# A change to a kernel

A Trainium2 kernel in raw Bass. Each change is traced through the code before it is run; then its result is given, and at the end why.

## The inputs

From the reference program:

~~~python
D_MODEL = 1024
BATCH = 1
SEQ = 256
DEPTH = 1
DEC_BATCH = 1
DEC_SEQ = 2048
PAST_LEN = 128
MIX_POOL = D_MODEL // 4
MIX_LRU = D_MODEL // 2
MIX_CONV = D_MODEL // 4
MIX_WIDTH = MIX_POOL + MIX_LRU + MIX_CONV
IN_COLS = MIX_POOL + 2 * MIX_LRU + 2 * MIX_CONV
POOL_WINDOWS = (2, 4, 8, 16)
POOL_GROUPS = len(POOL_WINDOWS)
POOL_GROUP_WIDTH = MIX_POOL // POOL_GROUPS
LRU_HEADS = 8
LRU_HEAD_DIM = MIX_LRU // LRU_HEADS
LRU_CONV_WIDTH = 4
RG_C = 8.0
CONV_WIDTH = 31
CONV_GROUPS = 4
N_EXPERTS = 16
CAPACITY_FACTOR = 2
D_FF_EXPERT = 11 * D_MODEL // 8
RMS_EPS = 1e-6
GN_EPS = 1e-5
kernel_name = 'hybrid_pool_rglru_conformer_ec_encoder'
~~~

The reference program's inputs, by name, type and shape:

~~~text
x_prompt: float32 [1, 256, 1024]
x_sample: float32 [1, 2048, 1024]
norm1_g: float32 [1, 1024]
w_in: float32 [1, 1024, 1792]
pool_w: float32 [1, 4, 64, 64]
pool_scale: float32 [1, 256]
lru_conv_w: float32 [1, 4, 512]
lru_conv_b: float32 [1, 512]
lru_wa: float32 [1, 2, 8, 64, 64]
lru_ba: float32 [1, 2, 512]
lru_wx: float32 [1, 2, 8, 64, 64]
lru_bx: float32 [1, 2, 512]
lru_lambda: float32 [1, 2, 512]
conv_dw_w: float32 [1, 31, 256]
conv_dw_b: float32 [1, 256]
conv_gn_g: float32 [1, 256]
conv_gn_b: float32 [1, 256]
conv_pw_w: float32 [1, 256, 256]
conv_pw_b: float32 [1, 256]
w_out: float32 [1, 1024, 1024]
norm2_g: float32 [1, 1024]
router_w: float32 [1, 1024, 16]
exp_w_gate: float32 [1, 16, 1024, 1408]
exp_w_up: float32 [1, 16, 1024, 1408]
exp_w_down: float32 [1, 16, 1408, 1024]
final_g: float32 [1024]
~~~

## The kernel

This version passes the check below. Parts that the changes do not touch are left out, as marked.

~~~python
from contextlib import ExitStack
import concourse.bass as bass
from concourse import mybir
F32 = mybir.dt.float32
F32R = mybir.dt.float32r
BF16 = mybir.dt.bfloat16
I32 = mybir.dt.int32
ALU = mybir.AluOpType
ACT = mybir.ActivationFunctionType
AX = mybir.AxisListType
P = 128
D = 1024
KD = D // P
SAMPLE, PROMPT = 2048, 256
T = SAMPLE + PROMPT
NT = T // P
ST = SAMPLE // P
PTL = PROMPT // P
E = 16
FF = 11 * D // 8
KF = FF // P
CAP_S = 2 * SAMPLE // E
CAP_P = 2 * PROMPT // E
SLOTS = CAP_S + CAP_P
PITCH = 320
BLK = 32
NB = SLOTS // BLK
NLRU = 4
RMS_EPS = 1e-6
GN_EPS = 1e-5
PAD = 16
ROW = PAD + SAMPLE + PAD + PROMPT + PAD
LO, HI = PAD, ROW - PAD
SEQ = [(PAD, SAMPLE), (PAD + SAMPLE + PAD, PROMPT)]
SEG = [(512 * s, PAD + 512 * s, 512) for s in range(SAMPLE // 512)] + [(SAMPLE, SEQ[1][0], PROMPT)]
NS = len(SEG)
C_IDENT, C_MEAN, C_TRI, C_ONES, C_SAME, C_IOTA = 0, 128, 256, 384, 512, 640
C_ID = 896
C_EDGE = C_ID + 2 * NT
C_INVW = C_EDGE + 32
C_CAP = C_INVW + 2
C_PART = C_CAP + 2 * E
C_N = C_PART + 2
# ... lines 44 to 46 left out
V_GNB = V_GNG + 2
V_PWB = V_GNB + 2
V_PSC = V_PWB + 2
# ... lines 50 to 55 stand in the diff
PER_SLOT = CHUNKS // RAW
PARTS = P // CAP_P
QD = D // PARTS
# ... lines 59 to 61 left out
def wait(eng, sem, value):
    if isinstance(value, int) and value <= 0:
        return
    eng.wait_ge(sem, value)
def apart(eng, passed):
    eng.sem_inc(passed, 1)
class Steps:
    def __init__(self, eng, sem):
        self.eng, self.sem, self.base, self.n = eng, sem, 0, 0
    def done(self, ins):
        ins.then_inc(self.sem, 1)
        self.n += 1
    def wait(self):
        self.eng.wait_ge(self.sem, self.base + self.n)
    def link(self, ins):
        self.done(ins)
        self.wait()
# ... lines 79 to 84 left out
def encoder_layer(nc, x, consts, vecs, norm1_g, w_in, pool_w, lru_wa, lru_wx, conv_pw_w, w_out,
                  norm2_g, router_w, w_gate, w_up, w_down, final_g, y):
    ctx = ExitStack()
    with ctx:
        sem_of = lambda name: ctx.enter_context(nc.semaphore(name))
        base = -(-nc.sbuf_base // 64) * 64
        limit = nc.sbuf_usable_end
        class Region:
            def __init__(self, at):
                self.at = at
            def take(self, name, shape, dt):
                size = 2 if dt == BF16 else 4
                for n in shape[1:]:
                    size *= n
                t = nc.alloc_sbuf_tensor_at(name, shape, dt, offset=self.at)
                self.at = -(-(self.at + size) // 32) * 32
                assert self.at <= limit, (name, self.at, limit)
                return t
        keep = Region(base)
        cst = keep.take("cst", [P, C_N], F32)
# ... lines 105 to 127 left out
        w_ring_at = lower.at
# ... lines 129 to 132 left out
        rows_at = lower.at
        rows = lower.take("rows", [P, 12, ROW], F32)
# ... lines 135 to 162 left out
        pos_hi = late.take("pos_hi", [P, NT], F32)
        pos_lo = late.take("pos_lo", [P, NT], F32)
# ... lines 165 to 180 stand in the diff
        s5 = Region(keep.at)
        w_h = s5.take("w_h", [P, SPLIT, KF * P], F32R)
        w_l = s5.take("w_l", [P, SPLIT, KF * P], F32R)
        x_h = s5.take("x_h", [P, KD, PITCH], F32R)
        x_l = s5.take("x_l", [P, KD, PITCH], F32R)
        h_h = s5.take("h_h", [P, KF, PITCH], F32R)
        h_l = s5.take("h_l", [P, KF, PITCH], F32R)
# ... lines 188 to 206 left out
        ps = ctx.enter_context(nc.psum_tensor("ps", [P, 8, 512], F32))
        mixed = nc.dram_tensor("mixed", [D, T], F32, kind="Internal").ap()
        resid = nc.dram_tensor("resid", [T, D], F32, kind="Internal").ap()
# ... lines 210 to 212 left out
        def turned(ap, first=0, count=KD):
# ... lines 214 to 232 left out
        rows_zeroed = sem_of("rows_zeroed")
        w_ld = [sem_of(f"w_ld{p}") for p in range(2)]
        seg_full, seg_out = sem_of("seg_full"), sem_of("seg_out")
# ... lines 236 to 240 left out
        pooled = sem_of("pooled")
        mix_st = [sem_of(f"mix_st{i}") for i in range(5)]
        u_conv = sem_of("u_conv")
        bd_hi, bd_lo, u_hi, u_lo = (sem_of(n) for n in ("bd_hi", "bd_lo", "u_hi", "u_lo"))
        gate_t, lru_nb, lru_s, lru_i = (sem_of(n) for n in ("gate_t", "lru_nb", "lru_s", "lru_i"))
        ge_arg, ge_sig, ge_out = (sem_of(n) for n in ("ge_arg", "ge_sig", "ge_out"))
# ... lines 247 to 252 stand in the diff
            sem_of(n) for n in ("mi_hi", "mi_lo", "out_full", "resid_r", "s3_sd", "s3_hr", "s3_tr",
                                "s3_eva", "s3_evd", "rt_full", "logit_r"))
# ... lines 255 to 273 left out
        PER_L = 6
        FIRST_W = [10, 12, 11, 13, 0, 1, 2, 6]
        FIRST_G = [G_A0, G_G0, G_A1, G_G1, G_P0, G_P1, G_U, G_GT]
        x_rows = lambda t: x[bass.ds(t * P, P), :]
        def wo_in(k):
            if k % 4 < 2:
                return w_ring[:, k % 4, :, :].rearrange("p k n -> p (k n)")
            return rows[:, 7, (k % 4 - 2) * D:(k % 4 - 1) * D]
# ... lines 282 to 284 left out
        def over_tiles(e, body, step=None, per=0):
# ... lines 286 to 296 left out
        def ring_tiles(e, body, step=None, per=0):
# ... lines 298 to 308 left out
        def _(sp_eng):
# ... lines 310 to 348 left out
            def store_row(src, tile, s):
                for (c0, n), t0 in zip(SEQ, (0, SAMPLE)):
                    e.dma_start(mixed[bass.ds(tile * P, P), t0:t0 + n], rows[:, src, c0:c0 + n]
                                ).then_inc(mix_st[s], 16)
            e.wait_ge(seg_out, NS * (G_PM0 + 1))
            store_row(10, 0, 0)
            e.wait_ge(seg_out, NS * (G_PM1 + 1))
            store_row(11, 1, 1)
            e.wait_ge(seg_out, NS * (G_PW0 + 1))
            store_row(2, 6, 2)
            e.wait_ge(seg_out, NS * (G_PW1 + 1))
            store_row(4, 7, 3)
            with e.Fori(0, NLRU - 1) as l:
                for n, c in ((0, 3 + l), (1, 7 + l)):
                    e.wait_ge(seg_full, NS * (G_LOOP + PER_L * l - 1 + n))
                    apart(e, passed)
                    e.dma_start(w_ring[:, n, :, :], w_tile(c)).then_inc(w_ld[n], 16)
                e.wait_ge(seg_full, NS * (G_LOOP + PER_L * l + 4))
                apart(e, passed)
                bd_load(l + 1)
# ... lines 369 to 395 stand in the diff
                e.dma_start(resid[bass.ds(t * P, P), :], s3_r[:, p, :]).then_inc(resid_st[p], 16)
            def tokens_store(t, p):
                e.wait_ge(s3_hr, t + 1)
                apart(e, passed)
                e.dma_start(tokens[bass.ds(t * P, P), :], s3_h[:, p, :]).then_inc(tok_st[p], 16)
            def chunk_src(ex, n):
                if n < 2 * KF:
                    w = (w_gate, w_up)[n % 2][bass.ds(ex, 1), :, (n // 2) * P:(n // 2 + 1) * P]
                    return w.rearrange("a (k p) n -> p (a k) n", p=P)
                w = w_down[bass.ds(ex, 1), :, (n - 2 * KF) * P:(n - 2 * KF + 1) * P]
                return w.rearrange("a (k p) n -> p (a k) n", p=P)
            def chunk_load(ex, n):
                k = KD if n < 2 * KF else KF
# ... lines 409 to 414 stand in the diff
                            gain_of(norm2_g)[q, :, :].partition_broadcast(P)).then_inc(gain_b_ld, 16)
                for h in range(2):
                    for r in range(4):
                        at = 512 * h + P * r + BLK * q
                        e.dma_start(router[BLK * r:BLK * r + BLK, 2 * q + h, :], router_w[at:at + BLK, :]
# ... lines 420 to 470 left out
        def _(pool):
# ... lines 472 to 475 left out
            for c in (0, PAD + SAMPLE, ROW - PAD):
                e.memset(rows[:, 0:9, c:c + PAD], 0.0).then_inc(rows_zeroed, 1)
# ... lines 478 to 509 stand in the diff
            mid = slice(LO, HI)
            with e.Fori(0, NLRU) as l:
                e.wait_ge(ge_arg, l + 1)
                e.tensor_tensor(rows[:, 6, mid], rows[:, 6, mid], rows[:, 8, mid], ALU.mult).then_inc(ge_out, 1)
                for d in range(2):
                    e.wait_ge(seg_out, NS * (G_LOOP + PER_L * l + 2 * d + 2))
                    it = rows[:, 1 + 3 * d, mid]
                    e.tensor_tensor(it, it, rows[:, 9, mid], ALU.mult).then_inc(lru_i, 1)
                e.wait_ge(ge_sig, l + 1)
                e.tensor_tensor(rows[:, 8, mid], rows[:, 8, mid], rows[:, 6, mid], ALU.mult).then_inc(ge_out, 1)
# ... lines 520 to 552 left out
        def _(act):
            e = act
            step = Steps(e, act_step)
            def rms(x_ap, junk, which, q, ready):
                one = slice(q, q + 1)
                step.link(e.activation(junk, x_ap, ACT.Square, accum_out=ssq[:, which, one]))
                e.activation(sdev[:, which, one], ssq[:, which, one], ACT.Sqrt, bias=RMS_EPS,
                             scale=1.0 / D).then_inc(ready, 1)
# ... lines 561 to 634 left out
                evac(G_PW0 + i, C[i], ACT.Identity, bias=vec[:, V_PWB + i:V_PWB + i + 1],
                     between=((1, lambda: u_high(0)),) if i == 1 else ())
            for s in (2, 3):
# ... lines 638 to 647 stand in the diff
                step.done(e.activation(vec_l[:], vec[:, bass.ds(V_LRU + l * L_N, L_N)], ACT.Identity))
                step.link(e.activation(sp_l[:].unsqueeze(2), sp[:, 5:7, bass.ds(l, 1), :], ACT.Identity))
                g0 = G_LOOP + PER_L * l
                def gate(d, k):
                    off = (L_BA, L_BX)[k]
                    for s, (t0, c0, n) in enumerate(SEG):
                        e.wait_ge(seg_full, NS * (g0 + 2 * d + k) + s + 1)
                        e.activation(rows[:, 3 * d + k, c0:c0 + n], ps[:, s, 0:n], ACT.Sigmoid,
                                     bias=at(off + d)).then_inc(seg_out, 1)
                gate(0, 0)
                gate(0, 1)
                if last:
                    wo_high(0, 1)
                gate(1, 0)
                e.wait_ge(ge_out, 2 * l + 1)
                e.activation(rows[:, 6, LO:HI], rows[:, 6, LO:HI], ACT.Sigmoid).then_inc(ge_sig, 1)
# ... lines 664 to 680 stand in the diff
                    bd_high(l + 1)
                    e.wait_ge(lru_out, l + 1)
                    evac(G_LOOP + PER_L * l + 5, 8, ACT.Identity, between=((1, lambda: u_high(l + 1)),))
            with e.Fori(0, NLRU - 1) as l:
# ... lines 685 to 688 left out
            def mix_hi(t, p, k):
                e.wait_ge(mi_ld[p], 16 * k + 16)
                wait(e, out_full, 2 * (t - 1))
                e.activation(mix_h[:, p, :, :], mix_in[:, p, :, :], ACT.Copy).then_inc(mi_hi, 1)
            def s3_evac(t, p):
                e.wait_ge(s3_tr, t + 1)
                wait(e, rt_full, t - 1)
                e.activation(s3_hT[:, p, 0:4, :], ps[:, 4, :].rearrange("p (k n) -> p k n", n=P),
                             ACT.Identity).then_inc(s3_eva, 1)
# ... lines 698 to 707 stand in the diff
            e.wait_ge(sm_max, 1)
            e.activation(aff[:], aff[:], ACT.Exp).then_inc(sm_exp, 1)
            for b in (1, 3):
                e.wait_ge(aff_turned, b + 1)
                e.activation(aff_t[:, 512 * b:512 * b + 512], ps[:, b, :], ACT.Copy).then_inc(aff_moved, 1)
            def high(ex, m):
                e.wait_ge(raw_ld[m % RAW], 16 * (PER_SLOT * ex + m // RAW + 1))
                e.wait_ge(w_used, CHUNKS * ex + m + 1)
                k = KD if m % CHUNKS < 2 * KF else KF
                e.activation(w_h[:, m % SPLIT, 0:k * P], raw[:, m % RAW, 0:k * P], ACT.Copy
                             ).then_inc(hi_done, 1)
            def x_high(nx, g):
                e.wait_ge(x_turned, 3 * nx + 3)
                if not (isinstance(nx, int) and nx == 0):
                    e.wait_ge(w_used, W_USED0 + CHUNKS * (nx - 1) + 2 * KF)
                e.activation(x_h[:, 4 * g:4 * g + 4, 0:SLOTS], xT[:, 4 * g:4 * g + 4, :], ACT.Copy
                             ).then_inc(xh_done, 1)
            def scaled_rows(ex):
                e.wait_ge(rel, REL0 + PER_REL * (ex + 1))
                e.wait_ge(list_moved, 2 * ex + 2)
                for c in range(NB):
                    e.activation(y_rows[:, c, :], y_rows[:, c, :], ACT.Copy, scale=gate_cur[:, c:c + 1]
# ... lines 730 to 736 stand in the diff
                        e.wait_ge(w_used, W_USED0 + CHUNKS * ex + n + 1)
                        e.wait_ge(rel, REL0 + PER_REL * ex + j - 1)
                        e.activation(sig[:, j % 2, :], ps[:, 2 * (j % 2), 0:SLOTS], ACT.Sigmoid
                                     ).then_inc(sig_done, 1)
                    if 2 <= n <= 2 * KF and n % 2 == 0:
# ... lines 742 to 747 stand in the diff
            e.wait_ge(out_full, 2 * NT)
            for m in range(AHEAD):
                high(0, m)
# ... lines 751 to 760 left out
        def _(pe):
# ... lines 762 to 764 left out
            def turn(bank, src, cols=(0, 4)):
                for k in range(*cols):
                    c = (k - cols[0]) * P
                    ins = e.transpose(ps[:, bank, c:c + P], src(k), ident)
# ... lines 769 to 778 left out
            with e.Fori(0, NS - 1) as s:
                for q in range(4):
                    n1_tile(4 * s + q + 2, q % 2, 0)
                    if q == 2:
# ... lines 783 to 785 left out
                        for k in range(KD):
                            ins = e.matmul(ps[:, bass.ds(s, 1), :].rearrange("p a n -> p (a n)"),
# ... lines 788 to 816 left out
            def mean_of(i, *segs):
                e.wait_ge(conv_done, i + 1)
                for s in segs:
                    t0, c0, n = SEG[s]
# ... lines 821 to 840 left out
            for i in range(2):
                e.wait_ge(pooled, i + 1)
# ... lines 843 to 847 left out
            def lru_tile(l, last):
                e.wait_ge(bd_lo, l + 1)
                e.wait_ge(u_lo, l + 1)
                for d in range(2):
                    for k in range(2):
                        g = G_LOOP + PER_L * l + 2 * d + k
                        segments(g, lambda s, t0, c0, n: [
                            (bd_parts[:, a, 2 * d + k, :], u_parts[:, b, c0:c0 + n])
                            for a, b in ((1, 0), (0, 1), (0, 0))])
                if not last:
                    for n in range(2):
                        e.wait_ge(w_ld[n], 16 * (4 + l + 1))
                        z_tile(G_LOOP + PER_L * l + 4 + n, (l, n))
# ... lines 861 to 874 stand in the diff
                wait(e, s3_eva, t)
                wait(e, s3_evd, t)
# ... lines 877 to 879 left out
            def s3_logits(t, p):
                e.wait_ge(s3_eva, t + 1)
                e.wait_ge(s3_evd, t + 1)
                wait(e, logit_r, t)
                for k in range(KD):
                    ins = e.matmul(ps[:, 6, 0:E], s3_hT[:, p, k, :], router[:, k, :],
                                   start=k == 0, stop=k == KD - 1)
                ins.then_inc(rt_full, 1)
            def s3_tile(t, p, k):
                first = isinstance(t, int) and t == 0
                e.wait_ge(mi_lo, t + 1)
                wait(e, resid_r, 2 * (t - 1))
# ... lines 892 to 904 stand in the diff
            def count(mask):
                for c, tiles in ((0, range(ST)), (E, range(ST, NT))):
                    for t in tiles:
                        ins = e.matmul(ps[:, 7, c:c + E], ones_bf[:], mask[:, t, :],
                                       start=t == tiles[0], stop=t == tiles[-1])
                return ins
            for t in range(NT):
                if t in (0, 8):
                    e.wait_ge(aff_ready, 2 + t // 8)
                ins = e.transpose(ps[:, t // 4, t % 4 * P:t % 4 * P + P],
                                  aff_rep[:, t, :, :].rearrange("p r e -> p (r e)"), ident)
                if t % 4 == 3 or t == NT - 1:
                    ins.then_inc(aff_turned, 1)
            for n in range(DIGITS):
                e.wait_ge(th_ge, n + 1)
                e.matmul(ps[:, 6, 0:2], same_e[:], hit[:], start=True, stop=True).then_inc(th_cnt, 1)
            e.wait_ge(thr_ready, 2)
            for g in range(2):
                ins = e.transpose(ps[:, 6, g * E:(g + 1) * E], thr_row[:, g, :], cst[0:E, C_IDENT:C_IDENT + E])
            ins.then_inc(thr_wide, 1)
            def ranks(mask):
                e.matmul(ps[:, 6, 0:NT * E], tri_bf[:], mask[:].rearrange("p t e -> p (t e)"),
                         start=True, stop=False, skip_group_check=True)
                for first, end in ((0, ST), (ST, NT)):
                    for t in range(first, end - 1):
                        n = end - 1 - t
                        ins = e.matmul(ps[:, 6, (t + 1) * E:end * E].rearrange("p (t e) -> p t e", e=E),
# ... lines 932 to 939 left out
            def slot_list(nx):
                e.wait_ge(oh_ready, 2 * nx + 2)
                wait(e, list_ready, nx)
                for c, tiles, n in ((0, range(ST), NB - 1), (NB - 1, range(ST, NT), 1)):
                    for t in tiles:
                        ins = e.matmul(ps[:, 4, 5 * c:5 * c + 5 * n], onehot[:, t, :],
# ... lines 946 to 991 left out
        def _(dve):
# ... lines 993 to 1051 left out
            for i in range(2):
# ... lines 1053 to 1059 left out
                for k in range(1, 31):
                    ins = e.scalar_tensor_tensor(out=rows[:, c, mid], in0=rows[:, v, LO - 15 + k:HI - 15 + k],
# ... lines 1062 to 1072 left out
            def lru_conv(l):
                at = lambda n: vec[:, bass.ds(V_LRU + l * L_N + n, 1)]
                u, c = rows[:, 7, :], rows[:, 9, mid]
                step.link(e.tensor_scalar(c, u[:, LO - 2:HI - 2], at(L_CW), at(L_CB), ALU.mult, ALU.add))
                for k in range(1, 4):
                    ins = e.scalar_tensor_tensor(out=c, in0=u[:, LO - 2 + k:HI - 2 + k], scalar=at(L_CW + k),
# ... lines 1079 to 1081 left out
                    else:
                        ins.then_inc(u_conv, 1)
                e.wait_ge(bd_hi, l + 1)
                e.tensor_tensor(bd_parts[:, 1, :, :], bd_w[:], bd_parts[:, 0, :, :].bitcast(F32), ALU.subtract
                                ).then_inc(bd_lo, 1)
# ... lines 1087 to 1089 left out
            def gn_mult(i):
                e.wait_ge(gn_norm, i + 1)
                e.wait_ge(centred, NS * (i + 1))
                e.tensor_tensor(rows[:, C[i], mid], rows[:, C[i], mid], rows[:, V[i], mid], ALU.mult
                                ).then_inc(gn_sil, 1)
            def gn_silu(i):
# ... lines 1096 to 1114 stand in the diff
                e.tensor_scalar(rows[:, 6, mid], rows[:, 6, mid], GELU_K * 0.044715, GELU_K, ALU.mult, ALU.add
# ... lines 1116 to 1121 stand in the diff
                    step.link(e.scalar_tensor_tensor(out=r, in0=ex, scalar=1.0, in1=r, op0=ALU.add, op1=ALU.mult))
# ... lines 1123 to 1144 stand in the diff
                    e.wait_ge(lru_i, 2 * l + 2)
                    lru_conv(l + 1)
                    e.wait_ge(mix_st[4], 32 * (l + 1))
            with e.Fori(0, NLRU - 1) as l:
# ... lines 1149 to 1152 left out
            def mix_low(t, p):
                e.wait_ge(mi_hi, t + 1)
                e.tensor_tensor(mix_l[:, p, :, :], mix_in[:, p, :, :], mix_h[:, p, :, :].bitcast(F32),
                                ALU.subtract).then_inc(mi_lo, 1)
            def s3_evac(t, p):
                e.wait_ge(s3_tr, t + 1)
                wait(e, rt_full, t - 1)
                e.tensor_copy(s3_hT[:, p, 4:8, :], ps[:, 5, :].rearrange("p (k n) -> p k n", n=P)
                              ).then_inc(s3_evd, 1)
            def s3_logits(t):
                e.wait_ge(rt_full, t + 1)
                e.tensor_copy(aff[:, bass.ds(t, 1), :].rearrange("p a e -> p (a e)"), ps[:, 6, 0:E]
                              ).then_inc(logit_r, 1)
            def s3_tile(t, p, k):
                first = isinstance(t, int) and t == 0
                if not (isinstance(t, int) and t == NT - 1):
                    mix_low(t + 1, 1 - p)
                e.wait_ge(s3x_ld[p], 16 * k + 16)
                wait(e, resid_st[p], 16 * k)
                for h in range(2):
                    cols = slice(512 * h, 512 * h + 512)
# ... lines 1174 to 1191 stand in the diff
            spread = lambda ap, n: ap.unsqueeze(2).to_broadcast([P, NT, n])
            step.link(e.tensor_reduce(smax[:, 0, :], aff[:], AX.X, ALU.max))
            e.tensor_tensor(aff[:], aff[:], spread(smax[:, 0, :], E), ALU.subtract).then_inc(sm_max, 1)
            e.wait_ge(sm_exp, 1)
            step.link(e.tensor_reduce(smax[:, 0, :], aff[:], AX.X, ALU.add))
            step.link(e.reciprocal(smax[:, 1, :], smax[:, 0, :]))
            e.tensor_tensor(aff[:], aff[:], spread(smax[:, 1, :], E), ALU.mult).then_inc(aff_ready, 1)
# ... lines 1199 to 1203 left out
            part = lambda n: gate_parts[:, :, :, n]
# ... lines 1205 to 1215 left out
            for b in (0, 2, 4):
                cols = slice(512 * b, min(512 * b + 512, T))
# ... lines 1218 to 1252 left out
            def low(ex, m):
                e.wait_ge(hi_done, CHUNKS * ex + m + 1)
                k = KD if m % CHUNKS < 2 * KF else KF
                e.tensor_tensor(w_l[:, m % SPLIT, 0:k * P], raw[:, m % RAW, 0:k * P],
                                w_h[:, m % SPLIT, 0:k * P].bitcast(F32), ALU.subtract).then_inc(lo_done, 1)
# ... lines 1258 to 1292 left out
            def read_list(nx):
                e.wait_ge(list_mm, nx + 1)
                wait(e, list_moved, 2 * nx)
# ... lines 1296 to 1302 left out
                e.tensor_tensor(gate_next[:], list_tmp[:], list_sb[:, :, 4], ALU.add).then_inc(list_ready, 1)
            def x_turn(nx, g):
                e.wait_ge(x_got[g], 48 * nx + 48)
                e.transpose(xT[:, :, 3 * BLK * g:3 * BLK * g + 3 * BLK].rearrange("p k (c n) -> p c k n", n=BLK),
                            gathered[:, 3 * g:3 * g + 3, :].rearrange("p c (k i) -> p c k i", i=BLK)
                            ).then_inc(x_turned, 1)
            def x_low(nx, g):
                ks = slice(4 * g, 4 * g + 4)
                e.wait_ge(xh_done, 2 * nx + g + 1)
                e.tensor_tensor(x_l[:, ks, 0:SLOTS], xT[:, ks, :], x_h[:, ks, 0:SLOTS].bitcast(F32),
# ... lines 1313 to 1325 stand in the diff
                        e.wait_ge(sig_done, KF * ex + j + 1)
                        step.link(e.tensor_tensor(sig[:, j % 2, :], g, sig[:, j % 2, :], ALU.mult))
                        e.wait_ge(w_used, W_USED0 + CHUNKS * ex + n + 1)
                        e.wait_ge(hh_done, HH0 + KF * ex + j - 1)
                        e.tensor_tensor(hid[:, j % 2, :], u, sig[:, j % 2, :], ALU.mult).then_inc(rel, 1)
                    if n == 4 and not last:
# ... lines 1332 to 1339 stand in the diff
                        dd = n - 2 * KF
                        e.wait_ge(w_used, W_USED0 + CHUNKS * ex + n + 1)
                        if dd == 0:
                            e.wait_ge(rows_free, ex + 1)
                        e.transpose(y_rows[:, :, BLK * dd:BLK * dd + BLK],
                                    ps[:, 2 + dd % 2, 0:SLOTS].rearrange("p (c n) -> p c n", n=BLK)
# ... lines 1346 to 1362 left out
            def f_tile(t, q, k):
# ... lines 1364 to 1368 left out
                for r in range(PARTS):
                    cols = slice(QD * r, QD * r + QD)
                    ins = e.scalar_tensor_tensor(out=fin_y[:, p, :].rearrange("p (k n) -> p k n", k=KD)[:, :, BLK * r:BLK * r + BLK],
# ... lines 1372 to 1400 left out
    for half in range(2):
# ... lines 1402 to 1408 left out
    cols = lambda v: v.reshape(-1, P).T
# ... lines 1410 to 1435 left out
~~~

## The check

Each version is built for the chip and then run in the instruction-level simulator with its race detector on. The run must end, and the outputs must be finite and agree with the reference within bounds. A version can fail by a data race, a semaphore race, a deadlock, NaN or inf, wrong values, a read of memory that it has not written, or a refusal by the build. The simulator fills memory that was never written with NaN and refuses most reads of bytes that still belong to an earlier tile.

## Change 1, to the kernel above

~~~diff
--- before.py
+++ after.py
@@ -50,6 +50,10 @@
 V_LRU = V_PSC + 2
 L_CW, L_CB, L_BA, L_BX, L_LAM, L_N = 0, 4, 5, 7, 9, 11
 V_N = V_LRU + NLRU * L_N
+LK = NLRU
+EARLY_K = [0, 1, 6, 7]
+WO_ORDER = EARLY_K + [2, 3, 4, 5]
+E_X, E_IN, E_MIX, E_PS = 3, 2, 3, 4
 RAW, SPLIT = 6, 5
 AHEAD = SPLIT - 1
 CHUNKS = 2 * KF + KD
@@ -165,16 +169,23 @@
         s3 = Region(keep.at)
         wo_h = s3.take("wo_h", [P, KD, D], F32R)
         wo_l = s3.take("wo_l", [P, KD, D], F32R)
+        hT_at = s3.at
         s3_hT = s3.take("s3_hT", [P, 2, KD, P], F32)
         assert s3.at <= keep.at + KD * T * 4
-        s3 = Region(w_ring_at)
-        mix_in = s3.take("mix_in", [P, 2, KD, P], F32)
-        mix_h = s3.take("mix_h", [P, 2, KD, P], F32R)
-        mix_l = s3.take("mix_l", [P, 2, KD, P], F32R)
+        s3 = Region(rows_at)
+        mix_in = s3.take("mix_in", [P, 2, LK, P], F32)
+        mix_h = s3.take("mix_h", [P, 2, LK, P], F32R)
+        mix_l = s3.take("mix_l", [P, 2, LK, P], F32R)
         s3_x = s3.take("s3_x", [P, 2, D], F32)
         s3_r = s3.take("s3_r", [P, 2, D], F32)
         s3_h = s3.take("s3_h", [P, 2, D], F32)
         gain_b = s3.take("gain_b", [P, D], F32)
+        early = Region(rows_at + 4 * ROW * 10)
+        e_in = early.take("e_in", [P, E_IN, 4, P], F32)
+        e_h = early.take("e_h", [P, E_MIX, 4, P], F32R)
+        e_l = early.take("e_l", [P, E_MIX, 4, P], F32R)
+        e_x = [Region(at).take(f"e_x{n}", [P, D], F32)
+               for n, at in enumerate((hT_at, hT_at + 4 * D, w_ring_at + 2 * KD * P * 4))]
         raw_at = late_at - RAW * KF * P * 4
         assert s3.at <= raw_at, (s3.at, raw_at)
         raw = Region(raw_at).take("raw", [P, RAW, KF * P], F32)
@@ -247,6 +258,10 @@
         lru_out = sem_of("lru_out")
         wo_ld = [sem_of(f"wo_ld{q}") for q in range(4)]
         wo_hi, wo_lo = sem_of("wo_hi"), sem_of("wo_lo")
+        ex_ld = [sem_of(f"ex_ld{n}") for n in range(E_X)]
+        ei_ld = [sem_of(f"ei_ld{n}") for n in range(E_IN)]
+        e_st = [sem_of(f"e_st{n}") for n in range(E_X)]
+        ei_hi, ei_lo, e_full, e_sum = (sem_of(n) for n in ("ei_hi", "ei_lo", "e_full", "e_sum"))
         mi_ld = [sem_of(f"mi_ld{p}") for p in range(2)]
         s3x_ld = [sem_of(f"s3x_ld{p}") for p in range(2)]
         mi_hi, mi_lo, out_full, resid_r, s3_sd, s3_hr, s3_tr, s3_eva, s3_evd, rt_full, logit_r = (
@@ -369,27 +384,64 @@
                 e.wait_ge(lru_out, l + 1)
                 apart(e, passed)
                 store_row(6, 2 + l, 4)
-            for k in range(KD):
-                if k < 2:
-                    e.wait_ge(seg_full, NS * (G_LOOP + PER_L * (NLRU - 2) + 5 + k))
-                elif k < 4:
-                    e.wait_ge(u_conv, NLRU)
+            def wo_load(*places):
+                for n in places:
+                    k = WO_ORDER[n]
+                    if n < 2:
+                        e.wait_ge(seg_full, NS * (G_LOOP + PER_L * (NLRU - 2) + 5 + n))
+                    elif n < 4:
+                        e.wait_ge(u_conv, NLRU)
+                    else:
+                        e.wait_ge(wo_lo, n - 3)
+                    e.dma_start(wo_in(n), w_out[k * P:(k + 1) * P, :]).then_inc(wo_ld[n % 4], 16)
+            mix_v = mixed.rearrange("(k p) t -> p k t", p=P)
+            def early_mix(t):
+                if t < E_IN:
+                    e.wait_ge(seg_full, NS * (G_LOOP + PER_L * (NLRU - 1) + 4))
                 else:
-                    e.wait_ge(wo_lo, k - 3)
-                e.dma_start(wo_in(k), w_out[k * P:(k + 1) * P, :]).then_inc(wo_ld[k % 4], 16)
-            e.wait_ge(lru_out, NLRU)
-            store_row(6, 2 + NLRU - 1, 4)
+                    e.wait_ge(ei_lo, t - E_IN + 1)
+                for half in range(2):
+                    e.dma_start(e_in[:, t % E_IN, 2 * half:2 * half + 2, :],
+                                mix_v[:, 6 * half:6 * half + 2, t * P:(t + 1) * P]).then_inc(ei_ld[t % E_IN], 16)
+            def early_x(t):
+                if t < 2:
+                    e.wait_ge(seg_full, NS * (G_LOOP + PER_L * (NLRU - 2) + 6))
+                elif t == 2:
+                    e.wait_ge(bd_lo, NLRU)
+                    e.wait_ge(seg_full, NS * (G_PW1 + 1))
+                else:
+                    e.wait_ge(e_st[t % E_X], 16 * (t // E_X))
+                e.dma_start(e_x[t % E_X][:], x_rows(t)).then_inc(ex_ld[t % E_X], 16)
+            def early_store(t):
+                e.wait_ge(e_sum, 2 * t + 2)
+                e.dma_start(resid[t * P:(t + 1) * P, :], e_x[t % E_X][:]).then_inc(e_st[t % E_X], 16)
+            wo_load(0, 1, 2, 3)
             for s in range(4):
                 e.wait_ge(mix_st[s], 32)
+            for t in range(2):
+                early_mix(t)
+                early_x(t)
+            wo_load(4, 5, 6, 7)
+            early_x(2)
+            early_mix(2)
+            early_mix(3)
+            for t in range(NT):
+                if t + 4 < NT:
+                    early_mix(t + 4)
+                early_store(t)
+                if t + E_X < NT:
+                    early_x(t + E_X)
+                if t == 12:
+                    e.wait_ge(lru_out, NLRU)
+                    store_row(6, 2 + NLRU - 1, 4)
             e.wait_ge(mix_st[4], 32 * NLRU)
-            mix_v = mixed.rearrange("(k p) t -> p k t", p=P)
             def s3_load(t, p):
                 wait(e, mi_lo, t - 1)
                 apart(e, passed)
-                e.dma_start(mix_in[:, p, :, :], mix_v[:, :, bass.ds(t * P, P)]).then_inc(mi_ld[p], 16)
+                e.dma_start(mix_in[:, p, :, :], mix_v[:, 2:2 + LK, bass.ds(t * P, P)]).then_inc(mi_ld[p], 16)
                 wait(e, s3_sd, t - 1)
                 apart(e, passed)
-                e.dma_start(s3_x[:, p, :], x_rows(t)).then_inc(s3x_ld[p], 16)
+                e.dma_start(s3_x[:, p, :], resid[bass.ds(t * P, P), :]).then_inc(s3x_ld[p], 16)
             def resid_store(t, p):
                 e.wait_ge(resid_r, 2 * t + 2)
                 apart(e, passed)
@@ -409,6 +461,8 @@
                 e.dma_start(raw[:, n % RAW, 0:k * P].rearrange("p (k n) -> p k n", k=k),
                             chunk_src(ex, n)).then_inc(raw_ld[n % RAW], 16)
             e.wait_ge(wo_lo, KD)
+            for n in range(E_X):
+                e.wait_ge(e_st[n], 16 * (NT // E_X))
             s3_load(0, 0)
             for q in range(PARTS):
                 e.dma_start(gain_b[:, q * QD:(q + 1) * QD].rearrange("p (k i) -> p k i", k=KD),
@@ -478,32 +532,6 @@
             e.wait_ge(n1_tr, NT)
             for c in (0, PAD + SAMPLE, ROW - PAD):
                 e.memset(rows[:, 9:12, c:c + PAD], 0.0).then_inc(rows_zeroed, 1)
-            half = slice(64, 128)
-            Z, A, B = (10, 11), 6, 9
-            for i in range(2):
-                z = rows[:, Z[i], :]
-                e.wait_ge(seg_out, NS * (G_P0 + i + 1))
-                e.wait_ge(rows_zeroed, 6)
-                a, b = rows[:, A, :], rows[:, B, :]
-                step.link(e.tensor_tensor(a[:, 1:ROW], z[:, 0:ROW - 1], z[:, 1:ROW], ALU.add))
-                if i == 0:
-                    step.link(e.tensor_tensor(b[half, 2:ROW - 1], a[half, 1:ROW - 2],
-                                              a[half, 3:ROW], ALU.add))
-                else:
-                    step.link(e.tensor_tensor(b[:, 2:ROW - 1], a[:, 1:ROW - 2], a[:, 3:ROW], ALU.add))
-                    step.link(e.tensor_tensor(a[:, 4:ROW - 3], b[:, 2:ROW - 5], b[:, 6:ROW - 1], ALU.add))
-                    step.link(e.tensor_tensor(b[half, 8:ROW - 7], a[half, 4:ROW - 11],
-                                              a[half, 12:ROW - 3], ALU.add))
-                step.link(e.tensor_copy(a[half, LO:HI], b[half, LO:HI]))
-                for c0, n in SEQ:
-                    for first, c in ((0, c0), (8, c0 + n - 8)):
-                        edge = cst[:, C_EDGE + 16 * i + first:C_EDGE + 16 * i + first + 8]
-                        step.done(e.tensor_tensor(a[:, c:c + 8], a[:, c:c + 8], edge, ALU.mult))
-                step.wait()
-                step.link(e.tensor_scalar(a[:, LO:HI], a[:, LO:HI], cst[:, C_INVW + i:C_INVW + i + 1],
-                                          None, ALU.mult))
-                e.tensor_tensor(z[:, LO:HI], a[:, LO:HI], z[:, LO:HI], ALU.subtract).then_inc(pooled, 1)
-                e.wait_ge(pooled, i + 1)
             e.wait_ge(gn_out, 2)
             e.wait_ge(seg_full, NS * (G_PW1 + 1))
             e.memset(rows[:, 0:6, PAD + SAMPLE:PAD + SAMPLE + PAD], 0.0).then_inc(rows_zeroed, 1)
@@ -638,10 +666,16 @@
                 e.wait_ge(mix_st[s], 32)
             e.wait_ge(rows_zeroed, 7)
             e.wait_ge(sp_set, 2)
-            def wo_high(*ks):
-                for k in ks:
-                    e.wait_ge(wo_ld[k % 4], 16 * (k // 4 + 1))
-                    e.activation(wo_h[:, k, :], wo_in(k), ACT.Copy).then_inc(wo_hi, 1)
+            def wo_high(*places):
+                for n in places:
+                    e.wait_ge(wo_ld[n % 4], 16 * (n // 4 + 1))
+                    e.activation(wo_h[:, WO_ORDER[n], :], wo_in(n), ACT.Copy).then_inc(wo_hi, 1)
+            def early_high(*tiles):
+                for t in tiles:
+                    e.wait_ge(ei_ld[t % E_IN], 32 * (t // E_IN + 1))
+                    if t >= E_MIX:
+                        e.wait_ge(e_full, 2 * (t - E_MIX) + 2)
+                    e.activation(e_h[:, t % E_MIX, :, :], e_in[:, t % E_IN, :, :], ACT.Copy).then_inc(ei_hi, 1)
             def lru_tile(l, last):
                 at = lambda n: vec_l[:, n:n + 1]
                 spc = lambda k, d: sp_l[:, k - 5, d:d + 1]
@@ -664,17 +698,27 @@
                 if last:
                     wo_high(2, 3)
                 gate(1, 1)
+                if last:
+                    early_high(0, 1)
                 e.wait_ge(seg_out, NS * (g0 + 4))
                 for d in range(2):
                     r, ex = rows[:, 3 * d, LO:HI], rows[:, 3 * d + 2, LO:HI]
                     step.link(e.activation(ex, r, ACT.Exp, scale=spc(6, d)))
                     e.activation(r, r, ACT.Tanh, scale=spc(5, d)).then_inc(gate_t, 1)
+                if last:
+                    early_high(2)
                 for d in range(2):
                     e.wait_ge(lru_nb, 2 * l + d + 1)
                     r = rows[:, 3 * d, LO:HI]
                     e.activation(r, r, ACT.Sqrt, scale=-1.0).then_inc(lru_s, 1)
+                    if last:
+                        early_high(3 + d)
                 if last:
-                    wo_high(4, 5, 6, 7)
+                    early_high(5)
+                    wo_high(4, 5)
+                    early_high(6)
+                    wo_high(6, 7)
+                    early_high(*range(7, NT))
                 if not last:
                     e.wait_ge(u_conv, l + 1)
                     evac(G_LOOP + PER_L * l + 4, 7, ACT.Identity)
@@ -698,10 +742,10 @@
             def s3_tile(t, p, k):
                 if not (isinstance(t, int) and t == NT - 1):
                     mix_hi(t + 1, 1 - p, k + p)
+                e.wait_ge(resid_r, 2 * t + 2)
+                rms(s3_r[:, p, :], s3_x[:, p, :], 1, p, s3_sd)
                 if not (isinstance(t, int) and t == 0):
                     s3_evac(t - 1, 1 - p)
-                e.wait_ge(resid_r, 2 * t + 2)
-                rms(s3_r[:, p, :], s3_x[:, p, :], 1, p, s3_sd)
             mix_hi(0, 0, 0)
             over_tiles(e, s3_tile, step, 2)
             s3_evac(NT - 1, 1)
@@ -730,7 +774,8 @@
                                  ).then_inc(y_out, 1)
             def act_expert(ex, last):
                 for n in range(CHUNKS):
-                    if not (last and n + AHEAD >= CHUNKS):
+                    ahead = not (last and n + AHEAD >= CHUNKS)
+                    if ahead and n != 2 * KF:
                         high(ex, n + AHEAD)
                     if n < 2 * KF and n % 2 == 0:
                         j = n // 2
@@ -742,6 +787,8 @@
                         j = n // 2 - 1
                         e.wait_ge(rel, REL0 + PER_REL * ex + j + 1)
                         e.activation(h_h[:, j, 0:SLOTS], hid[:, j % 2, :], ACT.Copy).then_inc(hh_done, 1)
+                    if ahead and n == 2 * KF:
+                        high(ex, n + AHEAD)
                     if n in (2 * KF + 1, 2 * KF + 2) and not last:
                         x_high(ex + 1, n - 2 * KF - 1)
                 scaled_rows(ex)
@@ -861,14 +908,33 @@
             with e.Fori(0, NLRU - 1) as l:
                 lru_tile(l, False)
             lru_tile(NLRU - 1, True)
+            def early_half(t, h):
+                cols = slice(512 * h, 512 * h + 512)
+                if h == 0:
+                    e.wait_ge(ei_lo, t + 1)
+                    if t >= E_PS:
+                        e.wait_ge(e_sum, 2 * (t - E_PS) + 2)
+                n = 0
+                for m, k in enumerate(EARLY_K):
+                    for lhs, rhs in ((e_l, wo_h), (e_h, wo_l), (e_h, wo_h)):
+                        n += 1
+                        ins = e.matmul(ps[:, 2 * (t % E_PS) + h, :], lhs[:, t % E_MIX, m, :], rhs[:, k, cols],
+                                       start=n == 1, stop=n == 12)
+                ins.then_inc(e_full, 1)
+            e.wait_ge(wo_lo, 4)
+            e.wait_ge(seg_out, NS * (G_LOOP + PER_L * (NLRU - 1) + 4))
+            for t in range(NT):
+                for h in range(2):
+                    early_half(t, h)
+            e.wait_ge(e_sum, 2 * NT)
             def out_half(t, p, h):
                 cols = slice(512 * h, 512 * h + 512)
                 n = 0
-                for k in range(KD):
+                for k in range(LK):
                     for lhs, rhs in ((mix_l, wo_h), (mix_h, wo_l), (mix_h, wo_h)):
                         n += 1
-                        ins = e.matmul(ps[:, 2 * p + h, :], lhs[:, p, k, :], rhs[:, k, cols],
-                                       start=n == 1, stop=n == 3 * KD)
+                        ins = e.matmul(ps[:, 2 * p + h, :], lhs[:, p, k, :], rhs[:, 2 + k, cols],
+                                       start=n == 1, stop=n == 3 * LK)
                 ins.then_inc(out_full, 1)
             def s3_turn(t, p):
                 e.wait_ge(s3_hr, t + 1)
@@ -892,13 +958,14 @@
                 out_half(t, p, 0)
                 if isinstance(t, int) and t == 1:
                     e.wait_ge(gain_b_ld, 16 * 36)
+                if not (isinstance(t, int) and t < 2):
+                    s3_logits(t - 2, p)
+                out_half(t, p, 1)
                 if not first:
                     s3_turn(t - 1, 1 - p)
-                out_half(t, p, 1)
-                if not first:
-                    s3_logits(t - 1, 1 - p)
             e.wait_ge(wo_lo, KD)
             over_tiles(e, s3_tile)
+            s3_logits(NT - 2, 0)
             s3_turn(NT - 1, 1)
             s3_logits(NT - 1, 1)
             e.wait_ge(bf_set, 5)
@@ -1096,19 +1163,58 @@
                 e.wait_ge(gn_aff, i + 1)
                 e.tensor_tensor(rows[:, V[i], mid], rows[:, C[i], mid], rows[:, G[i], mid], ALU.mult
                                 ).then_inc(gn_out, 1)
+            def pool_mix(i):
+                half = slice(64, 128)
+                z, a, b = rows[:, 10 + i, :], rows[:, 6, :], rows[:, 9, :]
+                e.wait_ge(seg_out, NS * (G_P0 + i + 1))
+                e.wait_ge(rows_zeroed, 6)
+                step.link(e.tensor_tensor(a[:, 1:ROW], z[:, 0:ROW - 1], z[:, 1:ROW], ALU.add))
+                if i == 0:
+                    step.link(e.tensor_tensor(b[half, 2:ROW - 1], a[half, 1:ROW - 2],
+                                              a[half, 3:ROW], ALU.add))
+                else:
+                    step.link(e.tensor_tensor(b[:, 2:ROW - 1], a[:, 1:ROW - 2], a[:, 3:ROW], ALU.add))
+                    step.link(e.tensor_tensor(a[:, 4:ROW - 3], b[:, 2:ROW - 5], b[:, 6:ROW - 1], ALU.add))
+                    step.link(e.tensor_tensor(b[half, 8:ROW - 7], a[half, 4:ROW - 11],
+                                              a[half, 12:ROW - 3], ALU.add))
+                step.link(e.tensor_copy(a[half, LO:HI], b[half, LO:HI]))
+                for c0, n in SEQ:
+                    for first, c in ((0, c0), (8, c0 + n - 8)):
+                        edge = cst[:, C_EDGE + 16 * i + first:C_EDGE + 16 * i + first + 8]
+                        step.done(e.tensor_tensor(a[:, c:c + 8], a[:, c:c + 8], edge, ALU.mult))
+                step.wait()
+                e.scalar_tensor_tensor(out=z[:, mid], in0=a[:, mid], scalar=cst[:, C_INVW + i:C_INVW + i + 1],
+                                       in1=z[:, mid], op0=ALU.mult, op1=ALU.subtract).then_inc(pooled, 1)
+                e.wait_ge(pooled, i + 1)
             gn_mult(0)
             centre(1, 0, 1, 2, 3, 4)
             gn_silu(0)
+            pool_mix(0)
+            pool_mix(1)
             gn_mult(1)
             gn_silu(1)
             e.wait_ge(seg_out, NS * (G_U + 1))
-            e.wait_ge(pooled, 2)
             lru_conv(0)
-            def wo_low(*ks):
-                for k in ks:
-                    e.wait_ge(wo_hi, k + 1)
-                    e.tensor_tensor(wo_l[:, k, :], wo_in(k), wo_h[:, k, :].bitcast(F32), ALU.subtract
+            def wo_low(*places):
+                for n in places:
+                    k = WO_ORDER[n]
+                    e.wait_ge(wo_hi, n + 1)
+                    e.tensor_tensor(wo_l[:, k, :], wo_in(n), wo_h[:, k, :].bitcast(F32), ALU.subtract
                                     ).then_inc(wo_lo, 1)
+            def early_low(*tiles):
+                for t in tiles:
+                    e.wait_ge(ei_hi, t + 1)
+                    e.tensor_tensor(e_l[:, t % E_MIX, :, :], e_in[:, t % E_IN, :, :],
+                                    e_h[:, t % E_MIX, :, :].bitcast(F32), ALU.subtract).then_inc(ei_lo, 1)
+            def early_sum(*tiles):
+                for t in tiles:
+                    if t + E_MIX < NT:
+                        early_low(t + E_MIX)
+                    e.wait_ge(ex_ld[t % E_X], 16 * (t // E_X + 1))
+                    for h in range(2):
+                        part = e_x[t % E_X][:, 512 * h:512 * h + 512]
+                        e.wait_ge(e_full, 2 * t + h + 1)
+                        e.tensor_tensor(part, ps[:, 2 * (t % E_PS) + h, :], part, ALU.add).then_inc(e_sum, 1)
             def lru_tile(l, last):
                 e.wait_ge(seg_out, NS * (G_LOOP + PER_L * l))
                 step.link(e.tensor_tensor(rows[:, 6, mid], rows[:, 8, mid], rows[:, 8, mid], ALU.mult))
@@ -1116,6 +1222,7 @@
                                 ).then_inc(ge_arg, 1)
                 if last:
                     wo_low(0, 1, 2, 3)
+                    early_low(0, 1, 2)
                 for d in range(2):
                     r, ex = rows[:, 3 * d, mid], rows[:, 3 * d + 2, mid]
                     e.wait_ge(gate_t, 2 * l + d + 1)
@@ -1123,22 +1230,34 @@
                     step.done(e.tensor_scalar(ex, r, -1.0, 1.0, ALU.mult, ALU.add))
                     e.scalar_tensor_tensor(out=r, in0=r, scalar=-2.0, in1=r, op0=ALU.add, op1=ALU.mult
                                            ).then_inc(lru_nb, 1)
+                    if last:
+                        early_sum(d)
                 for d in range(2):
                     r, it = rows[:, 3 * d, mid], rows[:, 3 * d + 1, mid]
                     e.wait_ge(lru_s, 2 * l + d + 1)
                     e.wait_ge(lru_i, 2 * l + d + 1)
                     step.link(e.tensor_tensor(r, r, it, ALU.mult))
+                    if last:
+                        early_sum(2 + 2 * d)
                     for c0, n in SEQ:
                         cut = slice(c0, c0 + n) if d == 0 else slice(c0 + n - 1, c0 - 1, -1)
                         step.done(e.tensor_tensor_scan(rows[:, 3 * d + 1, cut], rows[:, 3 * d + 2, cut],
                                                        rows[:, 3 * d, cut], 0.0, ALU.mult, ALU.add))
+                    if last:
+                        early_sum(3 + 2 * d)
                 step.wait()
                 step.link(e.tensor_tensor(rows[:, 1, mid], rows[:, 1, mid], rows[:, 4, mid], ALU.add))
+                if last:
+                    early_sum(6)
                 e.wait_ge(ge_out, 2 * l + 2)
                 e.tensor_tensor(rows[:, 6, mid], rows[:, 1, mid], rows[:, 8, mid], ALU.mult
                                 ).then_inc(lru_out, 1)
                 if last:
-                    wo_low(4, 5, 6, 7)
+                    early_sum(7)
+                    wo_low(4, 5)
+                    early_sum(8)
+                    wo_low(6, 7)
+                    early_sum(*range(9, NT))
                 if not last:
                     e.wait_ge(seg_out, NS * (G_LOOP + PER_L * l + 5))
                     e.wait_ge(seg_full, NS * (G_LOOP + PER_L * l + 4))
@@ -1174,18 +1293,19 @@
                     e.wait_ge(out_full, 2 * t + h + 1)
                     e.tensor_tensor(turned(s3_r[:, p, :], 4 * h, 4), straight(ps[:, 2 * p + h, :], 4),
                                     straight(s3_x[:, p, cols], 4), ALU.add).then_inc(resid_r, 1)
-                    if h == 0 and not first:
-                        s3_evac(t - 1, 1 - p)
+                    if h == 0 and not (isinstance(t, int) and t < 2):
+                        s3_logits(t - 2)
+                if not first:
+                    s3_evac(t - 1, 1 - p)
                 e.wait_ge(s3_sd, t + 1)
                 def free():
                     wait(e, tok_st[p], 16 * k)
                     wait(e, s3_tr, t - 1)
                 normed(s3_h[:, p, :], s3_r[:, p, :], gain_b, 1, p, free).then_inc(s3_hr, 1)
-                if not first:
-                    s3_logits(t - 1)
             mix_low(0, 0)
             e.wait_ge(gain_b_ld, 16 * 36)
             over_tiles(e, s3_tile, step, 2)
+            s3_logits(NT - 2)
             s3_evac(NT - 1, 1)
             s3_logits(NT - 1)
             e.wait_ge(logit_r, NT)
@@ -1313,13 +1433,16 @@
                                 ALU.subtract).then_inc(xl_done, 1)
             def dve_expert(ex, last):
                 for n in range(CHUNKS):
-                    if not (last and n + AHEAD >= CHUNKS):
+                    ahead = not (last and n + AHEAD >= CHUNKS)
+                    if ahead and n != 2 * KF:
                         low(ex, n + AHEAD)
                     if 2 <= n <= 2 * KF and n % 2 == 0:
                         j = n // 2 - 1
                         e.wait_ge(hh_done, HH0 + KF * ex + j + 1)
                         e.tensor_tensor(h_l[:, j, 0:SLOTS], hid[:, j % 2, :], h_h[:, j, 0:SLOTS].bitcast(F32),
                                         ALU.subtract).then_inc(hl_done, 1)
+                    if ahead and n == 2 * KF:
+                        low(ex, n + AHEAD)
                     if n < 2 * KF and n % 2 == 1:
                         j = n // 2
                         g, u = ps[:, 2 * (j % 2), 0:SLOTS], ps[:, 2 * (j % 2) + 1, 0:SLOTS]
@@ -1332,8 +1455,8 @@
                         one_hots(ex + 1)
                     if n == 10 and not last:
                         read_list(ex + 1)
-                    if 2 * KF - 3 <= n < 2 * KF and not last:
-                        x_turn(ex + 1, n - 2 * KF + 3)
+                    if 2 * KF - 5 <= n < 2 * KF - 2 and not last:
+                        x_turn(ex + 1, n - 2 * KF + 5)
                     if n in (2 * KF + 2, 2 * KF + 3) and not last:
                         x_low(ex + 1, n - 2 * KF - 2)
                     if n >= 2 * KF:
~~~

### Trace

1. Hunks in diff order.
- Constants: LK=4, EARLY_K=[0,1,6,7], WO_ORDER, rings E_X=3, E_IN=2, E_MIX=3, E_PS=4.
- SBUF: the second s3 region moves to rows_at, mix_* shrink to 4 chunks; e_in, e_h, e_l at row 10 of rows; e_x[0], e_x[1] over s3_hT, e_x[2] at w_ring_at + 8192.
- New semaphores ex_ld, ei_ld, e_st, ei_hi, ei_lo, e_full, e_sum.
- SP: wo_load, early_mix, early_x, early_store; last store_row at t == 12; s3_load reads mix_v[:, 2:6] and resid; e_st wait.
- Pool: pooling block removed.
- ACT: wo_high by place, early_high in the last lru_tile, s3_evac after rms, high moved at n == 22.
- PE: early_half over banks 0..7, out_half over 4 chunks, s3_logits(t-2).
- DVE: pool_mix, wo_low, early_low, early_sum, s3_logits(t-2), low moved at n == 22, x_turn two trips earlier.

2. Space. ROW = 2352 floats = 9408 bytes. Rows 10 and 11 hold 18816 bytes; e_in 4096 + e_h 6144 + e_l 6144 = 16384 fits. The s3 region is 3×4096 + 3×8192 + 4096 = 40960 bytes, rows 0..4, and it shrank. s3_hT is 8192 bytes, exactly two e_x. The size of w_ring is left out, so e_x[2] cannot be placed further.

3. Early pipeline, deadlock question. Dependencies: high(t) needs ei_ld, and e_full ≥ 2(t-3)+2; low(t) needs ei_hi ≥ t+1; early_mix(t≥2) needs ei_lo ≥ t-1; PE tile t needs ei_lo ≥ t+1 and e_sum ≥ 2(t-4)+2.
SP order: wo_load(0..3), mix(0), x(0), mix(1), x(1), wo_load(4..7), x(2), mix(2), mix(3), loop. wo_load(4..7) waits wo_lo ≥ 1..4, given by DVE `wo_low(0, 1, 2, 3)` before `early_low(0, 1, 2)`. ACT wo_high(2,3) waits ge_out ≥ 2l+1, which needs ge_arg, issued before wo_low. No cycle.
ACT: high(0,1) after gate(1,1); mix(0,1) need seg_full only. Then Exp/Tanh, high(2): mix(2) needs ei_lo ≥ 1, met. DVE low(2) finishes, then gate_t is already posted.
DVE d=0: lru_nb, early_sum(0) starts with low(3), needing high(3). ACT: lru_nb ≥ 2l+1 is met, Sqrt, high(3) needs mix(3) (ei_lo ≥ 2) and e_full ≥ 2 (PE tile 0: ei_lo ≥ 1, wo_lo ≥ 4, seg_out). Met. ex_ld[0] is met.
early_sum(1): low(4) needs high(4) after the second Sqrt; mix(4) needs ei_lo ≥ 3 and comes first in SP trip 0. Met.
early_sum(2): low(5), mix(5) is in SP trip 1, after store(0) (e_sum ≥ 2) and x(3). In general sum(s) needs mix(s+3), issued in trip s-1 after store(s-2), and x(s), issued in trip s-3. All earlier work.
Trip 12 waits lru_out ≥ 4, posted before early_sum(7). wo_low(4,5) needs wo_high(4,5) after high(5). Last trips: low(17) in sum(14), e_sum ends at 36, e_st[n] at 16×6 = 96. The pipeline runs to its end.

4. Early rings, race question. e_in slot t%2: mix(t) waits low(t-2), which followed high(t-2). ei_ld gets 32 per tile, one tile in flight per slot. e_h slot: `e.wait_ge(e_full, 2 * (t - E_MIX) + 2)`; e_l is covered through ei_hi. e_x: x(t) waits the store of t-3. PSUM banks 2(t%4)+h: sum(t-4) is waited; tile 0 waits seg_out of gate(1,1). `e.wait_ge(e_sum, 2 * NT)` stands before out_half. Rows 10/11: the mix_st[0..3] waits precede early_mix. wo_h indices: places 0..3 give chunks 0,1,6,7; mix_v[:, 0:2] and [:, 6:8] match m = 0..3; out_half uses 2+k with mix_v[:, 2:6]. Consistent.

5. resid. s3_load(0) follows the e_st waits, so all early stores have landed. resid_store(t) waits resid_r ≥ 2t+2, which followed s3x_ld. s3_load writes rows 0..4 after mix_st[4] ≥ 128, which followed lru_out. s3_hT is first written after s3_tr, downstream of s3_load.

6. e_x[0], e_x[1] lie in the first s3 region, which the assert bounds by KD×T×4 from keep.at; x(0) waits seg_full ≥ NS×(G_LOOP + 6×2 + 6), the last z_tile. The occupant's declaration is left out.

7. pool_mix on DVE. Operands in SBUF; a[half], b[half] both start at partition 64; cst slices start at 0 with a. (a×invw) − z equals the removed pair. Rows 6 and 9 against V, C, G: those lists are left out. Does PE block before `pooled`? DVE gn_mult(1) needs gn_norm and centred; pool_mix waits only seg_out of G_P0/G_P1, among FIRST_G. `wait_ge(pooled, 2)` is replaced by the self-wait. The removed Pool waits (seg_out, rows_zeroed 6) are repeated in pool_mix; G_U evacuation into row 7 is untouched. Whether ACT or PE wait for pooled before producing gn_aff is left out; pooled now comes after gn_silu(0), which needs gn_aff ≥ 1 and gn_norm ≥ 1. In PE's printed order mean_of precedes the pooled wait, which fits.

8. s3 loop. PE tile t: out_half 0, logits(t-2, p), out_half 1, turn(t-1). Parity of t-2 is p, correct. logits(t-2) waits s3_eva/evd ≥ t-1, posted in ACT and DVE tile t-1, and logit_r ≥ t-2, posted by DVE logits(t-3) in tile t-1. DVE logits(t-2) in tile t waits rt_full ≥ t-1, posted before out_half 1. ACT evac(t-1) after rms(t) waits s3_tr ≥ t, needing s3_hr(t-1). DVE evac(t-1) then s3_sd(t). evac(u) waits rt_full ≥ u-1, i.e. logits(u-2), the prior reader of the slot. Tail: logits(16, 0), turn(17), logits(17). No cycle.
The guards `isinstance(t, int) and t < 2` require tiles 0 and 1 to be peeled; over_tiles is left out, and the existing `t == 1` test on PE points to that.
rms writes junk into s3_x slot p after resid_r; order unchanged.

9. Expert loop. At n = 22, high(26) moves after the h_h(10) copy, low after h_l. h_h(10) needs rel from DVE n = 21, earlier. Counter order of hi_done and lo_done is unchanged. x_turn at n = 17..19 writes xT; its previous readers x_high and x_low(ex) ran in expert ex-1, x_low on DVE with xl_done consumed by PE, whose w_used DVE has waited. x_got[g] depends on the gather after read_list at n = 10; the Pool lines are left out, but need list_ready and SP/ACT moves not shown.

10. Weighing. No printed line yields a cycle, a mismatch of counts or an unordered access. The riskiest new access is the DMA into e_in over rows 10/11 and e_x over aliased regions, closed by `e.wait_ge(mix_st[s], 32)`, the seg_full waits in early_mix/early_x, and `e.wait_ge(e_st[n], 16 * (NT // E_X))`. Remaining risk sits in omitted layout lines and the row 6/9 use. Forecast: it passes.

Verdict before the run: it passes the check (chance of passing: 62 in 100).

### Result

The version passed the check. It also gave the right result on a Trainium2 chip.

## Why change 1 passed

A near version deadlocked:

~~~text
DeadlockException: Deadlock detected!
simulate(): machine quiescent with 41 timeline(s) still parked — deadlock:
  core 0 I-1090: parked on SemWait { wait: SyncWait { sync_type: semaphore, id: 191, ant_name: Some("tok_st0"), wait_mode: sem_ge_imm, wait_value: Some(144), wait_reg: None }, receive_overhead_ns: 8 }
  core 0 I-18672: parked on SemWait { wait: SyncWait { sync_type: semaphore, id: 170, ant_name: Some("ei_hi"), wait_mode: sem_ge_imm, wait_value: Some(4), wait_reg: None }, receive_overhead_ns: 7 }
[cut]
~~~

From that version to this one:

~~~diff
--- before.py
+++ after.py
@@ -396,5 +396,5 @@
                     e.dma_start(wo_in(n), w_out[k * P:(k + 1) * P, :]).then_inc(wo_ld[n % 4], 16)
             mix_v = mixed.rearrange("(k p) t -> p k t", p=P)
-            def early_load(t):
+            def early_mix(t):
                 if t < E_IN:
                     e.wait_ge(seg_full, NS * (G_LOOP + PER_L * (NLRU - 1) + 4))
@@ -404,4 +404,5 @@
                     e.dma_start(e_in[:, t % E_IN, 2 * half:2 * half + 2, :],
                                 mix_v[:, 6 * half:6 * half + 2, t * P:(t + 1) * P]).then_inc(ei_ld[t % E_IN], 16)
+            def early_x(t):
                 if t < 2:
                     e.wait_ge(seg_full, NS * (G_LOOP + PER_L * (NLRU - 2) + 6))
@@ -418,12 +419,17 @@
             for s in range(4):
                 e.wait_ge(mix_st[s], 32)
-            early_load(0)
-            early_load(1)
+            for t in range(2):
+                early_mix(t)
+                early_x(t)
             wo_load(4, 5, 6, 7)
-            early_load(2)
+            early_x(2)
+            early_mix(2)
+            early_mix(3)
             for t in range(NT):
+                if t + 4 < NT:
+                    early_mix(t + 4)
                 early_store(t)
                 if t + E_X < NT:
-                    early_load(t + E_X)
+                    early_x(t + E_X)
                 if t == 12:
                     e.wait_ge(lru_out, NLRU)
~~~

The weakest place is the order in which SP issues the early loads and stores. The Trainium skill's page "DMA: Bandwidth & Descriptors" states that semaphore waits happen on the issuing sequencer before dispatch, so one blocked wait holds every later DMA on SP. The rest comes from the code. `early_sum(t)` begins with `early_low(t + E_MIX)`, so the mix load of tile t+3 must be issued before `early_store(t)` waits for `e_sum`.

The near version issued `early_load(t + E_X)` after `early_store(t)`. `early_store(0)` waits `e_sum` ≥ 2. `early_sum(0)` first runs `early_low(3)`, which waits `ei_hi` ≥ 4. `early_high(3)` waits `ei_ld[1]` ≥ 64, which needs the load of tile 3, queued behind that store. The message shows I-18672 parked on `ei_hi` at 4, the value of `e.wait_ge(ei_hi, t + 1)` at t = 3. I-1090 on `tok_st0` at 144 is likely a later waiter stalled behind the cycle.

This version splits the load. `early_mix(3)` stands before the loop and `early_mix(t + 4)` before `early_store(t)`. Tile s+3 is then loaded in trip s−1 and needs only `ei_lo` ≥ s+2, the earlier store's `e_sum` ≥ 2s−2, that store's `e_st` (waited by `early_x(s + 1)`) and, for tile 17, `lru_out` ≥ 4. `early_x(t + E_X)` stays after the store because it waits on `e_st`. The near version on a chip: not run.

The trace in hindsight. Step 3 decided it: `mix(s+3)` is issued in trip s−1, behind store(s−2) and no later early store.

Step 3, "mix(0,1) need seg_full only", is false: on SP they also stand behind `wo_load(0, 1, 2, 3)` and `mix_st[0..3]` ≥ 32. Step 7, "pool_mix waits only seg_out", is false: it also waits `rows_zeroed` ≥ 6 and `pooled` ≥ i+1. Step 5, "s3_load writes rows 0..4", is false: `mix_in` (bytes 0 to 4096) and `s3_x` (bytes 12288 to 20480) lie in rows 0..2; rows 0..4 hold the whole region. None of these changes the outcome.

Steps 2 and 6 (placement of `e_x`), 7 (rows 6 and 9), 8 (`over_tiles` peeling) and 9 (`xl_done` on PE, `x_got`) rested on left-out lines. The pass settles those doubts for this run.

To carry over. When a consumer engine does look-ahead work for tile t+k before it signals tile t, check that the engine issuing the DMAs puts the load of tile t+k ahead of its wait on tile t's signal. Run the first loop trip by hand with real semaphore values.
